# A change to a kernel

A Trainium2 kernel in Tile. Each change is traced through the code before it is run; then its result is given, and at the end why.

## The inputs

From the reference program:

~~~python
D_MODEL = 2048
BATCH = 1
SEQ = 512
DEPTH = 1
GLA_HEADS = 4
GLA_DK = D_MODEL // 2 // GLA_HEADS
GLA_DV = D_MODEL // GLA_HEADS
GLA_GATE_RANK = 16
GLA_GATE_NORM = 16.0
GDN_HEADS = 16
GDN_DK = D_MODEL // GDN_HEADS
GDN_DV = D_MODEL // GDN_HEADS
CONV_K = 4
CHUNK = 64
N_BRANCH = 2
BRANCH_W = D_MODEL
NORM_EPS = 1e-6
LN_EPS = 1e-5
DEEPNORM_ALPHA = (2 * DEPTH) ** 0.25
DEEPNORM_BETA = (8 * DEPTH) ** -0.25
GLA_QK = GLA_HEADS * GLA_DK
GLA_V = GLA_HEADS * GLA_DV
GDN_QK = GDN_HEADS * GDN_DK
GDN_V = GDN_HEADS * GDN_DV
IN_SPLITS = (GLA_QK, GLA_QK, GLA_V, GLA_V, GLA_GATE_RANK,
             GDN_QK, GDN_QK, GDN_V, GDN_V, GDN_HEADS, GDN_HEADS,
             N_BRANCH * D_MODEL)
IN_IS_VALUE = (False, False, True, False, False,
               False, False, True, False, False, False,
               False)
IN_TOTAL = sum(IN_SPLITS)
CONV_CH = 2 * GDN_QK + GDN_V
kernel_name = "gla_gdn_gated_parallel_deepnorm_adaln"
_first_inputs = setup_inputs
~~~

The reference program's inputs, by name, type and shape:

~~~text
x: float32 [1, 512, 2048]
c: float32 [1, 2048]
w_ada: float32 [1, 2048, 6144]
b_ada: float32 [1, 6144]
w_in: float32 [1, 2048, 18480]
w_gk2: float32 [1, 16, 1024]
b_gk2: float32 [1, 1024]
conv_w: float32 [1, 4, 6144]
a_log: float32 [1, 16]
dt_bias: float32 [1, 16]
gla_norm_w: float32 [1, 512]
gdn_norm_w: float32 [1, 128]
w_branch: float32 [1, 2, 2048, 2048]
w_out: float32 [1, 2048, 2048]
ln_g: float32 [1, 2048]
ln_b: float32 [1, 2048]
~~~

## The kernel

This version passes the check below. Parts that the changes do not touch are left out, as marked.

~~~python
import math
from contextlib import ExitStack
import concourse.bass as bass
import concourse.tile as tile
from concourse import mybir
from concourse._compat import with_exitstack
F32 = mybir.dt.float32
F32R = mybir.dt.float32r
U8 = mybir.dt.uint8
AF = mybir.ActivationFunctionType
ALU = mybir.AluOpType
AX = mybir.AxisListType
PSUM = bass.MemoryType.PSUM
DRAM = bass.MemoryType.DRAM
P = 128
T = 512
D = 2048
KT = D // P
NC = T // P
HL = 4
HD = 16
BB = 16
NORM_EPS = 1e-6
LN_EPS = 1e-5
ALPHA = 2.0 ** 0.25
CST = 16512
@with_exitstack
def hybrid_layer(ctx, tc, io, out):
    nc = tc.nc
    V, S, G, PE = nc.vector, nc.scalar, nc.gpsimd, nc.tensor
    cst = ctx.enter_context(tc.tile_pool(name="cst", bufs=1))
    wp = ctx.enter_context(tc.tile_pool(name="wp", bufs=2))
    actp = ctx.enter_context(tc.tile_pool(name="actp", bufs=32))
    mgp = ctx.enter_context(tc.tile_pool(name="mgp", bufs=2))
    psp = ctx.enter_context(tc.tile_pool(name="psp", bufs=3, space=PSUM))
    psm = ctx.enter_context(tc.tile_pool(name="psm", bufs=4, space=PSUM))
    pso = ctx.enter_context(tc.tile_pool(name="pso", bufs=1, space=PSUM))
    drp = ctx.enter_context(tc.tile_pool(name="drp", bufs=1, space=DRAM))
    def cload(name, shape, dt=F32):
        t = cst.tile(shape, dt, name=name)
        G.dma_start(t, io[name])
        return t
    ident = cload("ident", [P, P])
    lmask = cst.tile([P, 3, P], F32, name="lmask")
    G.dma_start(lmask, io["lmask"][:, 4:7])
    lmask8 = cst.tile([P, 7, P], U8, name="lmask8")
    with tc.tile_pool(name="lm", bufs=1) as lmp:
        lm = lmp.tile([P, 7, P], F32, name="lm")
        G.dma_start(lm, io["lmask"])
        V.tensor_copy(lmask8, lm)
    bmask = cload("bmask", [P, P // BB, BB])
    ident16 = cload("ident16", [P, BB, BB])
    ones = cst.tile([P, P], F32, name="ones")
    V.memset(ones, 1.0)
    rmask = cst.tile([P, NC, P], F32, name="rmask")
# ... lines 56 to 63 left out
    hwgla = cst.tile([P, 4], F32, name="hwgla")
    V.tensor_scalar(hwgla, wgla, 0.5, None, ALU.mult)
    hwgdn = cst.tile([P, 1], F32, name="hwgdn")
    V.tensor_scalar(hwgdn, wgdn, 0.5, None, ALU.mult)
    bada1 = cst.tile([P, 16], F32, name="bada1")
    V.tensor_scalar(bada1, bada[:, 16:32], 1.0, None, ALU.add)
    hbgate = cst.tile([P, 16], F32, name="hbgate")
    V.tensor_scalar(hbgate, bada[:, 32:48], 0.5, None, ALU.mult)
    acc_ss = cst.tile([P, 48], F32, name="acc_ss")
    cb_eps4 = cst.tile([P, 1], F32, name="cb_eps4")
# ... lines 74 to 81 stand in the diff
    for u in upad:
        V.memset(u[:, 0:3], 0.0)
    d_sm = drp.tile([2, HD, T], F32, name="d_sm")
    d_u = drp.tile([HD, NC, CST], F32, name="d_u")
    d_t = drp.tile([2, HD, NC * P, BB], F32, name="d_t")
    d_yg = drp.tile([KT, P, T], F32, name="d_yg")
    d_yl = drp.tile([KT, P, T], F32, name="d_yl")
# ... lines 89 to 104 stand in the diff
        lo = pool.tile([P, T], F32R, name=f"{tag}l", tag=tag, bufs=32)
        V.tensor_tensor(lo, src, hi.bitcast(F32), ALU.subtract)
        return hi, lo
    def mm3(ps, wh, wl, ah, al, start, stop):
# ... lines 109 to 128 stand in the diff
                for c in range(NC):
                    a = slice(c * P, (c + 1) * P)
                    ah, al = act[kt]
                    PE.matmul(pss[c], ah[:, a], hi[:, w], start=kt == 0, stop=False)
# ... lines 133 to 144 stand in the diff
                    for n in range(2):
                        w = slice(n * T, (n + 1) * T)
                        ps = pss[c, 2 * n2 + n]
                        PE.matmul(ps, ah[:, a], hi[:, w], start=kt == 0, stop=False)
# ... lines 149 to 154 stand in the diff
        th = pool.tile([P, D], F32, name="cth")
        S.activation(th, cb, AF.Tanh, scale=0.5)
        cs2 = pool.tile([P, D], F32, name="cs2")
        V.scalar_tensor_tensor(cs2, th, 1.0, cb, ALU.add, ALU.mult)
        return cs2, th
    def ada_dot(pool, cs2, junk, j):
        wt = pool.tile([P, D], F32, name="wada", bufs=4)
        nc.sync.dma_start(wt, io["wada"][j])
        V.scalar_tensor_tensor(junk, wt, 1.0, cs2, ALU.mult, ALU.mult,
                               accum_out=acc_ss[:, j:j + 1])
    h = []
    def eight():
        ps = [psp.tile([P, T], F32, name="pj") for _ in range(3)]
        ps += [pso.tile([P, T], F32, name="ot")]
        return ps + [psm.tile([P, T], F32, name="ms") for _ in range(4)]
    with tc.tile_pool(name="ada", bufs=1) as adp:
# ... lines 171 to 173 left out
        def make_h(kt):
            ada_dot(adp, cs2, junk, kt)
            ada_dot(adp, cs2, junk, KT + kt)
            xt = adp.tile([P, T], F32, name="xt", bufs=2)
            nc.sync.dma_start(xt, io["xT"][kt])
            V.tensor_scalar(scs[:, kt:kt + 1], acc_ss[:, kt:kt + 1], 0.5,
                            bada[:, kt:kt + 1], ALU.mult, ALU.add)
            V.tensor_scalar(scs[:, 16 + kt:17 + kt], acc_ss[:, 16 + kt:17 + kt], 0.5,
                            bada1[:, kt:kt + 1], ALU.mult, ALU.add)
            hf = adp.tile([P, T], F32, name="hf", bufs=2)
# ... lines 184 to 191 stand in the diff
        HK = KT // 2
# ... lines 193 to 213 stand in the diff
                V.tensor_tensor(ps[j], ps[j], part[:, j], ALU.add)
                first.append(ps[j])
            else:
                V.tensor_tensor(part[:, j], ps[j], part[:, j], ALU.add)
# ... lines 218 to 228 stand in the diff
    hb = cst.tile([P, NC, HD], F32, name="hb")
    neb = cst.tile([P, NC, HD], F32, name="neb")
    with tc.tile_pool(name="small", bufs=1) as smp:
        S.copy(lrT, sm[0:16])
        smt = smp.tile([P, T], F32, name="smt")
        G.memset(smt, 0.0)
        t1 = smp.tile([P, T], F32, name="t1")
        t2 = smp.tile([P, T], F32, name="t2")
        b = slice(32, 48)
        a = slice(64, 80)
        S.activation(t1[b], sm[b], AF.Tanh, scale=0.5)
        V.tensor_scalar(smt[b], t1[b], 0.5, 0.5, ALU.mult, ALU.add)
        S.activation(t1[a], sm[a], AF.Abs, bias=prm[a, 0:1])
        S.activation(t1[a], t1[a], AF.Exp, scale=-1.0)
        S.activation(t1[a], t1[a], AF.Ln, bias=1.0)
        V.tensor_scalar(t2[a], sm[a], prm[a, 0:1], 0.0, ALU.add, ALU.max)
        V.tensor_tensor(t2[a], t2[a], t1[a], ALU.add)
        ea = smp.tile([P, 1], F32, name="ea")
        S.activation(ea[a], prm[a, 1:2], AF.Exp)
        V.tensor_scalar(t2[a], t2[a], ea[a], -1.0, ALU.mult, ALU.mult)
        V.tensor_tensor_scan(smt[a], rmask.rearrange("p c t -> p (c t)")[a], t2[a], 0.0,
                             ALU.mult, ALU.add)
        G.dma_start(d_sm[0], smt[b])
        G.dma_start(d_sm[1], smt[a])
        pt = psm.tile([P, NC, P], F32, name="ms")
        for c in range(NC):
            PE.transpose(pt[:, c], smt[:, c * P:(c + 1) * P], ident)
        S.copy(colT, pt)
        eT = smp.tile([P, NC, HD], F32, name="eT")
# ... lines 258 to 269 stand in the diff
                w = convw[:, wi]
                S.activation(ac, ps, AF.Copy, scale=w[:, 3:4])
                for j in range(3):
                    V.scalar_tensor_tensor(ac, u[:, j:j + T], w[:, j:j + 1], ac,
                                           ALU.mult, ALU.add)
# ... lines 275 to 305 stand in the diff
                G.dma_start(bB, d_sm[0, hd:hd + 1].partition_broadcast(P))
                dm = gp.tile([P, NC, P], F32, name="dm")
                V.tensor_tensor(dm, c4(cB),
                                colT[:, :, 64 + hd:65 + hd].broadcast_to([P, NC, P]),
                                ALU.subtract)
                G.affine_select(out=dm, in_=dm, pattern=[[0, NC], [1, P]],
                                compare_op=ALU.is_ge, fill=-1.0e30, base=0,
                                channel_multiplier=-1)
# ... lines 314 to 359 stand in the diff
                        ti[:, 0:i, 0:i].rearrange("p j k -> p k j"),
# ... lines 361 to 372 stand in the diff
                        full.rearrange("p c (b k) -> p c b k", k=BB),
                        cm.unsqueeze(2).broadcast_to([P, NC, P // BB, BB]),
# ... lines 375 to 421 stand in the diff
                        sn = gp.tile([P, P], F32, name="st", bufs=3)
                        if c == 0:
                            V.tensor_copy(sn, pu)
                        else:
# ... lines 426 to 448 stand in the diff
            G.dma_start(wgk2, io["wgk2"])
            for hd in range(HL):
                q = lp.tile([P, 2, T], F32, name="q")
# ... lines 452 to 460 stand in the diff
                    PE.matmul(pg, wgk2[:, j * P:(j + 1) * P], lrT, start=True, stop=True)
                    t1 = lp.tile([P, T], F32, name="t1")
                    S.activation(t1, pg, AF.Abs, bias=bgk2[:, j:j + 1])
                    S.activation(t1, t1, AF.Exp, scale=-1.0)
                    S.activation(t1, t1, AF.Ln, bias=1.0)
                    t2 = lp.tile([P, T], F32, name="t2")
                    V.tensor_scalar(t2, pg, bgk2[:, j:j + 1], 0.0, ALU.add, ALU.min)
# ... lines 468 to 474 stand in the diff
                at = lp.tile([P, NC, T], F32, name="at")
                pa = psm.tile([P, NC, P], F32, name="ms")
                for c in range(NC):
                    for i in range(2):
                        a = slice(c * P, (c + 1) * P)
                        PE.matmul(pa[:, c], k[:, i, a], q[:, i, a], start=i == 0, stop=i == 1)
                V.tensor_tensor(at[:, :, 0:P], pa, ident.unsqueeze(1).broadcast_to([P, NC, P]),
                                ALU.mult)
                for lv in range(7):
                    B = 1 << lv
# ... lines 485 to 487 left out
                    ref = cv[:, :, 0, B - 1:B].broadcast_to([P, T // B, B])
                    e = lp.tile([P, 2, T], F32, name="e", bufs=2)
                    ev = blocks(e)
                    V.tensor_tensor(ev[:, :, 0], ref, cv[:, :, 0], ALU.subtract)
                    V.tensor_tensor(ev[:, :, 1], cv[:, :, 1], ref, ALU.subtract)
                    S.activation(e, e, AF.Exp, scale=1.0 / 16.0)
                    V.tensor_tensor(ev[:, :, 0], ev[:, :, 0], blocks(k)[:, :, 0], ALU.mult)
                    V.tensor_tensor(ev[:, :, 1], ev[:, :, 1], blocks(q)[:, :, 1], ALU.mult)
                    pl = psm.tile([P, NC, P], F32, name="ms")
                    for c in range(NC):
                        for i in range(2):
                            a = slice(c * P, (c + 1) * P)
                            PE.matmul(pl[:, c], e[:, i, a], e[:, i, a], start=i == 0, stop=i == 1)
                    V.copy_predicated(at[:, :, 0:P],
                                      lmask8[:, lv:lv + 1].broadcast_to([P, NC, P]), pl)
                F = lp.tile([P, 2, T], F32, name="F")
                S.activation(F, cum, AF.Exp, scale=1.0 / 16.0)
                Gt = lp.tile([P, 2, T], F32, name="Gt")
                c8 = cum.rearrange("p i (c t) -> p (i c) t", t=P)
                V.tensor_tensor(Gt.rearrange("p i (c t) -> p (i c) t", t=P),
                                c8[:, :, P - 1:P].broadcast_to([P, 2 * NC, P]), c8, ALU.subtract)
                S.activation(Gt, Gt, AF.Exp, scale=1.0 / 16.0)
# ... lines 510 to 518 left out
                S.copy(q3[:, :, 0:P], qf[:, :, 2 * P:3 * P])
                px = psm.tile([P, NC, P], F32, name="ms")
                for i in range(2):
                    PE.matmul(px[:, 1], Gt[:, i, 0:P], qf[:, i, P:2 * P], start=i == 0, stop=i == 1)
                for i in range(2):
                    PE.matmul(px[:, 2:4].rearrange("p c t -> p (c t)"), k0[:, i], q3[:, i],
                              start=i == 0, stop=i == 1)
                S.copy(at[:, 0, P:], px[:, 1:4].rearrange("p c t -> p (c t)"))
                px = psm.tile([P, NC, P], F32, name="ms")
                for i in range(2):
                    PE.matmul(px[:, 0:2].rearrange("p c t -> p (c t)"), Gt[:, i, P:2 * P], q3[:, i],
                              start=i == 0, stop=i == 1)
                for i in range(2):
                    PE.matmul(px[:, 2], Gt[:, i, 2 * P:3 * P], qf[:, i, 3 * P:], start=i == 0,
                              stop=i == 1)
                S.copy(at[:, 1, P:3 * P], px[:, 0:2].rearrange("p c t -> p (c t)"))
                S.copy(at[:, 2, P:2 * P], px[:, 2])
                of = lp.tile([P, 4, T], F32, name="of")
                sqs = []
                for j in range(4):
                    po = psm.tile([P, T], F32, name="ms")
                    for c in range(NC):
                        PE.matmul(po[:, c * P:], v[:, c, j * P:(j + 1) * P], at[:, c, 0:T - c * P],
                                  start=c == 0, stop=c == NC - 1)
                    S.copy(of[:, j], po)
                    sq = lp.tile([P, T], F32, name="sq", bufs=4)
                    S.activation(sq, of[:, j], AF.Square)
                    sqs.append(sq)
                ps = psm.tile([P, T], F32, name="ms")
                for j in range(4):
                    PE.matmul(ps, ones, sqs[j], start=j == 0, stop=j == 3)
# ... lines 550 to 556 stand in the diff
                    V.tensor_tensor(of[:, j], of[:, j], rn, ALU.mult)
                    V.scalar_tensor_tensor(of[:, j], of[:, j], hwgla[:, j:j + 1], th,
# ... lines 559 to 569 stand in the diff
            ada_dot(adp, cs2, junk, 32 + j)
# ... lines 571 to 577 stand in the diff
            raw = bp.tile([P, T], F32, name="yraw", bufs=2)
# ... lines 579 to 594 stand in the diff
            G.dma_start(d_m[j], mj)
# ... lines 596 to 602 stand in the diff
            t = bp.tile([P, T], F32, name="mt", bufs=2)
            V.scalar_tensor_tensor(t, g, 1.0, ps, ALU.add, ALU.mult)
            V.tensor_tensor(t, t, mj, ALU.add)
            mg.append(split_act(t, bp, "y"))
        rows = {}
        for name, src in (("gate", d_gate.rearrange("j p -> (j p)").unsqueeze(0)),
                          ("ln_g", io["ln_g"]), ("ln_b", io["ln_b"])):
            for n in range(4):
                t = actp.tile([P, T], F32, name="act")
                G.dma_start(t, src[:, n * T:(n + 1) * T].partition_broadcast(P))
                rows[name, n] = t
        for half in range(2):
# ... lines 615 to 621 stand in the diff
                    rows_c = slice((c0 + c) * P, (c0 + c + 1) * P)
                    G.dma_start(x, io["x"][rows_c, n * T:(n + 1) * T])
                    rc = actp.tile([P, T], F32, name="act")
                    V.tensor_tensor(rc, pss[c, n], rows["gate", n], ALU.mult)
                    V.scalar_tensor_tensor(rc, x, ALPHA, rc, ALU.mult, ALU.add)
                    V.bn_stats(stats[c][:, n], rc)
                    r[c, n] = rc
            for c in range(2):
                mv = bp.tile([P, 2], F32, name="mv", bufs=2)
                V.bn_aggr(mv, stats[c].rearrange("p a b -> p (a b)"))
                rs = bp.tile([P, 1], F32, name="rs", bufs=2)
                rsqrt_into(rs, mv[:, 1:2], cb_ln)
                nm = bp.tile([P, 1], F32, name="nm", bufs=2)
                V.scalar_tensor_tensor(nm, mv[:, 0:1], -1.0, rs, ALU.mult, ALU.mult)
                for n in range(4):
                    S.activation(r[c, n], r[c, n], AF.Identity, scale=rs, bias=nm)
                    V.tensor_tensor(r[c, n], r[c, n], rows["ln_g", n], ALU.mult)
                    (G if n % 4 == 1 else V).tensor_tensor(r[c, n], r[c, n], rows["ln_b", n],
                                                           ALU.add)
                    nc.sync.dma_start(
                        out[(c0 + c) * P:(c0 + c + 1) * P, n * T:(n + 1) * T], r[c, n])
def _layout(inputs):
    import numpy as np
    f = {k: np.asarray(v) for k, v in inputs.items()}
    w = f["w_in"][0]
    offs = np.cumsum([0, 1024, 1024, 2048, 2048, 16, 2048, 2048, 2048, 2048, 16, 16, 4096])
    seg = [w[:, offs[i]:offs[i + 1]] for i in range(12)]
    lq, lk, lv, lg, lr, dq, dk, dv, dz, db, da, mg = seg
    def colt(a):
        n = a.shape[1] // P
        return np.ascontiguousarray(
            a.reshape(2, 8, P, n, P).transpose(3, 0, 2, 1, 4)).reshape(n, 2, P, 1024)
    def rowt(a):
        n = a.shape[1] // T
        return np.ascontiguousarray(
            a.reshape(8, 2, P, n, T).transpose(3, 0, 2, 1, 4)).reshape(n, 8, P, 1024)
    small = np.zeros((D, P), np.float32)
# ... lines 659 to 665 stand in the diff
    prm[64:80, 1] = f["a_log"][0]
    s = np.arange(P)
    lm = np.zeros((P, 7, P), np.float32)
    for l in range(7):
        B = 1 << l
        same = (s[:, None] // (2 * B)) == (s[None, :] // (2 * B))
        lm[:, l] = same & (s[:, None] % (2 * B) < B) & (s[None, :] % (2 * B) >= B)
    bm = np.zeros((P, P // BB, BB), np.float32)
    bm[s, s // BB] = 1.0
    return {
        "ident": np.eye(P, dtype=np.float32),
        "lmask": lm,
        "bmask": bm,
        "ident16": np.ascontiguousarray(
            np.broadcast_to(np.eye(BB, dtype=np.float32), (P, BB, BB))),
        "x": f["x"][0],
        "xT": np.ascontiguousarray(f["x"][0].T).reshape(KT, P, T),
        "c": f["c"],
        "wada": np.ascontiguousarray(f["w_ada"][0].T).reshape(48, P, D),
        "bada": np.ascontiguousarray(f["b_ada"][0].reshape(48, P).T),
        "wfirst": first.reshape(KT, P, 1024),
        "wearly": np.ascontiguousarray(mg[:, :8 * P]).reshape(KT, P, 1024),
        "wqkv": colt(qkv[:, 3 * P:]),
        "wz": colt(dz),
        "wlq": colt(lq),
        "wlk": colt(lk),
        "wlv": rowt(lv),
        "wlg": colt(lg),
        "wmg": colt(mg[:, 12 * P:]),
        "wbr": np.concatenate([colt(f["w_branch"][0, 0]), colt(f["w_branch"][0, 1])]),
        "wout": np.ascontiguousarray(
            f["w_out"][0].reshape(KT, P, 2, 1024).transpose(0, 2, 1, 3)),
        "convw": np.ascontiguousarray(f["conv_w"][0].reshape(4, 48, P).transpose(2, 1, 0)),
        "prm": prm,
        "wgk2": f["w_gk2"][0],
        "bgk2": np.ascontiguousarray(f["b_gk2"][0].reshape(8, P).T),
        "wgla": np.ascontiguousarray(f["gla_norm_w"][0].reshape(4, P).T),
        "wgdn": np.ascontiguousarray(f["gdn_norm_w"][0].reshape(1, P).T),
# ... lines 704 to 706 left out
def kernel(**inputs):
    import numpy as np
# ... lines 709 to 711 left out
    arrays = {f"in_{k}_dram": np.ascontiguousarray(v) for k, v in _layout(inputs).items()}
    io = {k[3:-5]: nc.dram_tensor(k, v.shape, mybir.dt.from_np(v.dtype), kind="ExternalInput").ap()
          for k, v in arrays.items()}
    out = nc.dram_tensor("out_dram", (T, D), F32, kind="ExternalOutput").ap()
    with tile.TileContext(nc) as tc:
        hybrid_layer(tc, io, out)
    res = run(nc, [arrays], core_ids=[0])
    return res.results[0]["out_dram"].reshape(1, T, D)
~~~

## The check

Each version is built for the chip and then run in the instruction-level simulator with its race detector on. The run must end, and the outputs must be finite and agree with the reference within bounds. A version can fail by a data race, a semaphore race, a deadlock, NaN or inf, wrong values, a read of memory that it has not written, or a refusal by the build. The simulator fills memory that was never written with NaN and refuses most reads of bytes that still belong to an earlier tile. Tile gives a tile its slot at its first write; tiles of one tag take their slots in the order in which the code first writes them, while other ready work may be reordered; a deadlock over slots is found when the kernel is built.

## Change 1, to the kernel above

~~~diff
--- before.py
+++ after.py
@@ -74,8 +74,10 @@
     V.memset(cb_eps4, 4 * NORM_EPS)
     cb_eps = cst.tile([P, 1], F32, name="cb_eps")
     V.memset(cb_eps, NORM_EPS)
-    cb_q = cst.tile([P, 1], F32, name="cb_q")
-    V.memset(cb_q, -0.5 * math.log(P))
+    cb_epsq = cst.tile([P, 1], F32, name="cb_epsq")
+    V.memset(cb_epsq, 4 * P * NORM_EPS * NORM_EPS)
+    onesr = cst.tile([P, P], F32R, name="onesr")
+    V.memset(onesr.bitcast(F32), 1.0)
     cb_ln = cst.tile([P, 1], F32, name="cb_ln")
     V.memset(cb_ln, LN_EPS)
     upad = [cst.tile([P, T + 3], F32, name=f"upad{i}") for i in range(2)]
@@ -89,16 +91,20 @@
     d_mg = drp.tile([2 * KT, P, T], F32, name="d_mg")
     d_m = drp.tile([KT, P, T], F32, name="d_m")
     d_gate = drp.tile([KT, P], F32, name="d_gate")
-    def split(raw, lo_eng=None):
-        hi = wp.tile([P, 1024], F32R, name="whi", bufs=3)
-        S.copy(hi, raw)
-        lo = wp.tile([P, 1024], F32R, name="wlo", bufs=3)
-        (lo_eng or V).tensor_tensor(lo, raw, hi.bitcast(F32), ALU.subtract)
-        return hi, lo
-    def wload(src, lo_eng=None):
-        raw = wp.tile([P, 1024], F32, name="wraw", bufs=3)
-        nc.sync.dma_start(raw, src)
-        return split(raw, lo_eng)
+    units = []
+    ready = []
+    AHEAD = 3
+    def unit():
+        while units and len(ready) < AHEAD:
+            src = units.pop(0)
+            raw = wp.tile([P, 1024], F32, name="wraw", bufs=3)
+            nc.sync.dma_start(raw, src)
+            hi = wp.tile([P, 1024], F32R, name="whi", bufs=AHEAD)
+            S.copy(hi, raw)
+            lo = wp.tile([P, 1024], F32R, name="wlo", bufs=AHEAD)
+            V.tensor_tensor(lo, raw, hi.bitcast(F32), ALU.subtract)
+            ready.append((hi, lo))
+        return ready.pop(0)
     def split_act(src, pool, tag):
         hi = pool.tile([P, T], F32R, name=f"{tag}h", tag=tag, bufs=32)
         S.copy(hi, src)
@@ -109,20 +115,24 @@
         PE.matmul(ps, wh, ah, start=start, stop=False)
         PE.matmul(ps, wl, ah, start=False, stop=False)
         PE.matmul(ps, wh, al, start=False, stop=stop)
-    def proj_col(src, act):
+    def col_steps(act):
         ps = psp.tile([P, T], F32, name="pj")
         for half in range(2):
-            hi, lo = wload(src[half])
+            hi, lo = unit()
             for kk in range(8):
                 kt = half * 8 + kk
                 c = slice(kk * P, (kk + 1) * P)
                 mm3(ps, hi[:, c], lo[:, c], act[kt][0], act[kt][1], kt == 0, kt == KT - 1)
+                yield ps
+    def proj_col(act):
+        for ps in col_steps(act):
+            pass
         return ps
-    def proj_row(src, act):
+    def proj_row(act):
         pss = [psp.tile([P, T], F32, name="pj") for _ in range(3)]
         pss.append(pso.tile([P, T], F32, name="ot"))
         for u in range(8):
-            hi, lo = wload(src[u])
+            hi, lo = unit()
             for k2 in range(2):
                 kt = 2 * u + k2
                 w = slice(k2 * T, (k2 + 1) * T)
@@ -133,12 +143,12 @@
                     PE.matmul(pss[c], ah[:, a], lo[:, w], start=False, stop=False)
                     PE.matmul(pss[c], al[:, a], hi[:, w], start=False, stop=kt == KT - 1)
         return pss
-    def proj_rows(src, act, c0):
+    def proj_rows(act, c0):
         banks = eight()
         pss = {(c, n): banks[4 * c + n] for c in range(2) for n in range(4)}
         for kt in range(KT):
             for n2 in range(2):
-                hi, lo = wload(src[kt, n2])
+                hi, lo = unit()
                 for c in range(2):
                     a = slice((c0 + c) * P, (c0 + c + 1) * P)
                     ah, al = act[kt]
@@ -149,6 +159,28 @@
                         PE.matmul(ps, ah[:, a], lo[:, w], start=False, stop=False)
                         PE.matmul(ps, al[:, a], hi[:, w], start=False, stop=kt == KT - 1)
         return pss
+    NMF = 6
+    units += [io["wfirst"][kt] for kt in range(KT // 2)]
+    units += [io["wearly"][kt] for kt in range(KT)]
+    units += [io["wfirst"][kt] for kt in range(KT // 2, KT)]
+    def use(src, tiles, per=2):
+        for j in tiles:
+            units.extend(src[j, u] for u in range(per))
+    for hd in range(1, HD):
+        use(io["wqkv"], range(3 * hd - 3, 3 * hd))
+        use(io["wz"], [hd - 1])
+    use(io["wz"], [HD - 1])
+    use(io["wmg"], range(NMF))
+    for hd in range(HL):
+        for i in range(2):
+            use(io["wlq"], [2 * hd + i])
+            use(io["wlk"], [2 * hd + i])
+        use(io["wlv"], [hd], 8)
+        use(io["wlg"], range(4 * hd, 4 * hd + 4))
+    use(io["wmg"], range(NMF, 20))
+    use(io["wbr"], range(2 * KT))
+    for half in range(2):
+        use(io["wout"], range(KT))
     def silu_c(pool):
         cb = pool.tile([P, D], F32, name="wada", bufs=4)
         G.dma_start(cb, io["c"].partition_broadcast(P))
@@ -184,8 +216,8 @@
             V.tensor_scalar(hf, xt, scs[:, 16 + kt:17 + kt], scs[:, kt:kt + 1],
                             ALU.mult, ALU.add)
             h.append(split_act(hf, actp, "act"))
-        def eight_mm(ps, src, kt, start, stop, lo_eng=None):
-            hi, lo = wload(src[kt], lo_eng)
+        def eight_mm(ps, kt, start, stop):
+            hi, lo = unit()
             for j in range(8):
                 c = slice(j * P, (j + 1) * P)
                 mm3(ps[j], hi[:, c], lo[:, c], h[kt][0], h[kt][1], start, stop)
@@ -193,21 +225,21 @@
         ps = eight()
         for kt in range(HK):
             make_h(kt)
-            eight_mm(ps, io["wfirst"], kt, kt == 0, kt == HK - 1, G)
+            eight_mm(ps, kt, kt == 0, kt == HK - 1)
         for j in range(8):
             S.copy(part[:, j], ps[j])
         ps = eight()
         for kt in range(KT):
             if kt < HK:
                 make_h(HK + kt)
-            eight_mm(ps, io["wearly"], kt, kt == 0, kt == KT - 1, G if kt < HK else V)
+            eight_mm(ps, kt, kt == 0, kt == KT - 1)
         for j in range(8):
             th = mgp.tile([P, T], F32, name="mth")
             S.activation(th, ps[j], AF.Tanh, scale=0.5)
             G.dma_start(d_mg[j], th)
         ps = eight()
         for kt in range(HK, KT):
-            eight_mm(ps, io["wfirst"], kt, kt == HK, kt == KT - 1)
+            eight_mm(ps, kt, kt == HK, kt == KT - 1)
         first = []
         for j in range(8):
             if j < 4:
@@ -218,11 +250,6 @@
                 th = mgp.tile([P, T], F32, name="mth")
                 S.activation(th, part[:, j], AF.Tanh, scale=0.5)
                 G.dma_start(d_mg[4 + j], th)
-    def merge_tile(j):
-        ps = proj_col(io["wmg"][j - 12], h)
-        th = mgp.tile([P, T], F32, name="mth")
-        S.activation(th, ps, AF.Tanh, scale=0.5)
-        G.dma_start(d_mg[j], th)
     sm = first[0]
     lrT = cst.tile([16, T], F32, name="lrT")
     colT = cst.tile([P, NC, P], F32, name="colT")
@@ -258,12 +285,53 @@
         S.activation(eT, colT[:, :, 64:80], AF.Exp)
         V.scalar_tensor_tensor(neb, eT, -1.0, colT[:, :, 32:48], ALU.mult, ALU.mult)
         V.tensor_scalar(hb, colT[:, :, 32:48], 0.5, None, ALU.mult)
+    L_CONV, L_SOLVE, L_STEP = 7.0, 25.0, 1.3
     def rsqrt_into(dst, ps, bias, scale=1.0, ebias=0.0):
         S.activation(dst, ps, AF.Ln, bias=bias, scale=scale)
         S.activation(dst, dst, AF.Exp, scale=-0.5, bias=ebias)
+    class Event:
+        def __init__(self):
+            self.at = None
+    def interleave(chains, filler, clock):
+        live = [[c, 0.0, None, 0.0] for c in chains]
+        while live:
+            best = None
+            for ch in live:
+                if ch[2] is not None:
+                    if ch[2].at is None:
+                        continue
+                    ch[1], ch[2] = max(clock[0], ch[2].at + ch[3]), None
+                if best is None or ch[1] < best[1]:
+                    best = ch
+            go = next((ch for ch in live if ch[2] is None and ch[1] <= clock[0]), None)
+            if go is None:
+                if next(filler, None) is not None:
+                    continue
+                assert best is not None
+                go = best
+                clock[0] = max(clock[0], go[1])
+            said = next(go[0], None)
+            if said is None:
+                live.remove(go)
+            elif isinstance(said, tuple):
+                go[2], go[3] = said
+            else:
+                go[1] = clock[0] + said
     def gdn_all():
+        clock = [0.0]
+        def spent(us):
+            clock[0] += us
+        def c4(ap):
+            return ap.rearrange("p (c t) -> p c t", t=P)
         with tc.tile_pool(name="gdn", bufs=2) as gp:
-            def conv(ps, wi):
+            conved = {(hd, x): Event() for hd in range(HD) for x in "kqv"}
+            gated = [Event() for _ in range(HD)]
+            solved = [Event() for _ in range(HD)]
+            ended = [Event() for _ in range(HD)]
+            prepared = [Event() for _ in range(HD)]
+            val = {}
+            def conv(ps, hd, x):
+                wi = hd + HD * "qkv".index(x)
                 u = upad[wi % 2]
                 S.copy(u[:, 3:], ps)
                 ac = gp.tile([P, T], F32, name="ac", bufs=3)
@@ -275,31 +343,39 @@
                 th = gp.tile([P, T], F32, name="th", bufs=1)
                 S.activation(th, ac, AF.Tanh, scale=0.5)
                 V.scalar_tensor_tensor(ac, th, 1.0, ac, ALU.add, ALU.mult)
-                return ac
-            def l2norm(dst, s2, ebias):
-                sq = gp.tile([P, T], F32, name="sq")
-                S.activation(sq, s2, AF.Square)
+                val[hd, x] = ac
+                conved[hd, x].at = clock[0]
+            def gate(ps, hd):
+                zs = gp.tile([P, T], F32, name="zs", bufs=2)
+                S.activation(zs, ps, AF.Tanh, scale=0.5)
+                V.scalar_tensor_tensor(zs, zs, 1.0, ps, ALU.add, ALU.mult)
+                val[hd, "z"] = zs
+                gated[hd].at = clock[0]
+            def stream():
+                todo = []
+                for hd in range(1, HD):
+                    todo += [(conv, hd, x) for x in "kqv"] + [(gate, hd - 1)]
+                todo += [(gate, HD - 1)] + [(merge_store, 12 + j) for j in range(NMF)]
+                for f, *args in todo:
+                    for ps in col_steps(h):
+                        spent(0.65)
+                        yield True
+                    f(ps, *args)
+            def sumsq(sq):
+                hi = gp.tile([P, T], F32R, name="sqh", bufs=1)
+                S.copy(hi, sq)
+                lo = gp.tile([P, T], F32R, name="sql", bufs=1)
+                V.tensor_tensor(lo, sq, hi.bitcast(F32), ALU.subtract)
+                return hi, lo
+            def ones_mm(parts):
                 ps = psm.tile([P, T], F32, name="ms")
-                PE.matmul(ps, ones, sq, start=True, stop=True)
-                rn = gp.tile([P, T], F32, name="rn")
-                rsqrt_into(rn, ps, cb_eps4, ebias=ebias)
-                V.tensor_tensor(dst, s2, rn, ALU.mult)
-            def col(hd, which):
-                i = hd * 3 + which
-                if i < 3:
-                    return first[1 + i]
-                return proj_col(io["wqkv"][i - 3], h)
-            def c4(ap):
-                return ap.rearrange("p (c t) -> p c t", t=P)
-            def c1(ap):
-                return ap.rearrange("p c t -> p (c t)")
+                PE.matmul(ps, onesr, parts[0], start=True, stop=False)
+                PE.matmul(ps, onesr, parts[1], start=False, stop=True)
+                spent(0.43)
+                return ps
             def prepare(hd):
-                kq = gp.tile([P, 2, T], F32, name="kq")
-                s2 = conv(col(hd, 0), hd)
-                l2norm(kq[:, 1], s2, cb_q)
-                s2 = conv(col(hd, 1), HD + hd)
-                l2norm(kq[:, 0], s2, 0.0)
-                sv = conv(col(hd, 2), 2 * HD + hd)
+                if hd >= 2:
+                    yield prepared[hd - 1], 0.0
                 cB = gp.tile([P, T], F32, name="cB", bufs=1)
                 G.dma_start(cB, d_sm[1, hd:hd + 1].partition_broadcast(P))
                 bB = gp.tile([P, T], F32, name="bB", bufs=1)
@@ -314,46 +390,73 @@
                 S.activation(dm, dm, AF.Exp)
                 eB = gp.tile([P, T], F32, name="eB", bufs=1)
                 S.activation(eB, cB, AF.Exp)
-                gl = gp.tile([P, NC], F32, name="gl")
+                gl = gp.tile([P, NC], F32, name="gl", bufs=3)
                 V.tensor_copy(gl, c4(eB)[:, :, P - 1])
+                yield conved[hd, "k"], L_CONV
+                s2 = val[hd, "k"]
+                sq = gp.tile([P, T], F32, name="sq", bufs=1)
+                S.activation(sq, s2, AF.Square)
+                parts = sumsq(sq)
+                yield 2.0
+                ps = ones_mm(parts)
+                rn = gp.tile([P, T], F32, name="rn", bufs=1)
+                rsqrt_into(rn, ps, cb_eps4)
+                if hd >= 3:
+                    yield ended[hd - 3], 0.0
+                kn = gp.tile([P, T], F32, name="kn", bufs=3)
+                V.tensor_tensor(kn, s2, rn, ALU.mult)
+                yield 4.0
+                pkk = psm.tile([P, NC, P], F32, name="ms")
+                pk = psm.tile([P, NC, P], F32, name="ms")
+                for c in range(NC):
+                    a = slice(c * P, (c + 1) * P)
+                    PE.matmul(pkk[:, c], kn[:, a], kn[:, a], start=True, stop=True)
+                for c in range(NC):
+                    PE.transpose(pk[:, c], kn[:, c * P:(c + 1) * P], ident)
+                spent(1.3)
+                um = gp.tile([P, NC, P], F32, name="um")
+                V.tensor_tensor(um, pkk, dm, ALU.mult)
+                V.tensor_tensor(um, um, c4(bB), ALU.mult)
+                G.dma_start(d_u[hd, :, 0:P * P].rearrange("c (s t) -> s c t", t=P), um)
+                kd = gp.tile([P, NC, P], F32, name="kd", bufs=3)
+                V.tensor_tensor(kd, pk, dm[:, :, P - 1:P].broadcast_to([P, NC, P]), ALU.mult)
+                val[hd] = dict(kn=kn, kd=kd, um=um, gl=gl)
+                solve(hd)
+                yield conved[hd, "q"], L_CONV
+                if hd >= 2:
+                    yield ended[hd - 2], 0.0
+                s2 = val[hd, "q"]
+                sqq = gp.tile([P, T], F32, name="sqq")
+                S.activation(sqq, s2, AF.Square, scale=P * math.sqrt(NORM_EPS))
+                pqk = psm.tile([P, NC, P], F32, name="ms")
+                for c in range(NC):
+                    a = slice(c * P, (c + 1) * P)
+                    PE.matmul(pqk[:, c], kn[:, a], s2[:, a], start=True, stop=True)
+                spent(0.87)
+                qd = gp.tile([P, NC, P], F32, name="qd")
+                V.tensor_tensor(qd, pqk, dm, ALU.mult)
+                qe = gp.tile([P, T], F32, name="qe")
+                V.tensor_tensor(qe, s2, eB, ALU.mult)
+                val[hd].update(qd=qd, qe=qe, sqq=sqq)
+                yield conved[hd, "v"], L_CONV
+                sv = val[hd, "v"]
                 pv = psm.tile([P, NC, P], F32, name="ms")
                 for c in range(NC):
                     PE.transpose(pv[:, c], sv[:, c * P:(c + 1) * P], ident)
+                spent(0.43)
                 vb = gp.tile([P, NC, P], F32, name="vb")
                 V.tensor_tensor(vb, pv, hb[:, :, hd:hd + 1].broadcast_to([P, NC, P]), ALU.mult)
-                pk = psm.tile([P, NC, P], F32, name="ms")
-                for c in range(NC):
-                    PE.transpose(pk[:, c], kq[:, 0, c * P:(c + 1) * P], ident)
-                kd = gp.tile([P, NC, P], F32, name="kd")
-                V.tensor_tensor(kd, pk, dm[:, :, P - 1:P].broadcast_to([P, NC, P]), ALU.mult)
-                pkk = psm.tile([P, NC, P], F32, name="ms")
-                for c in range(NC):
-                    a = slice(c * P, (c + 1) * P)
-                    PE.matmul(pkk[:, c], kq[:, 0, a], kq[:, 0, a], start=True, stop=True)
-                um = gp.tile([P, NC, P], F32, name="um")
-                V.tensor_tensor(um, pkk, dm, ALU.mult)
-                V.tensor_tensor(um, um, c4(bB), ALU.mult)
-                pqk = psm.tile([P, NC, P], F32, name="ms")
-                for c in range(NC):
-                    a = slice(c * P, (c + 1) * P)
-                    PE.matmul(pqk[:, c], kq[:, 0, a], kq[:, 1, a], start=True, stop=True)
-                qd = gp.tile([P, NC, P], F32, name="qd")
-                V.tensor_tensor(qd, pqk, dm, ALU.mult)
-                V.tensor_tensor(kq[:, 1], kq[:, 1], eB, ALU.mult)
-                G.dma_start(d_u[hd, :, 0:P * P].rearrange("c (s t) -> s c t", t=P), um)
-                return kq, vb, kd, um, qd, gl
-            def finish(hd, kq, vb, kd, um, qd, gl):
-                pz = proj_col(io["wz"][hd], h)
-                zs = gp.tile([P, T], F32, name="zs")
-                S.activation(zs, pz, AF.Tanh, scale=0.5)
-                V.scalar_tensor_tensor(zs, zs, 1.0, pz, ALU.add, ALU.mult)
+                val[hd]["vb"] = vb
+                prepared[hd].at = clock[0]
+            def solve(hd):
+                um = val[hd]["um"]
                 NI = NC * P // BB
-                mi = gp.tile([NI, BB, BB], F32, name="mi")
+                mi = gp.tile([NI, BB, BB], F32, name="mi", bufs=1)
                 blk = d_u[hd].rearrange("c x -> (c x)").rearrange("(i x) -> i x", x=P * BB + BB)
                 G.dma_start(mi, blk[:, 0:P * BB].rearrange("i (s t) -> i s t", t=P)[:, :, 0:BB])
-                ti = gp.tile([NI, BB, BB], F32, name="ti")
+                ti = gp.tile([NI, BB, BB], F32, name="ti", bufs=1)
                 V.tensor_copy(ti, ident16[0:NI])
-                tmp = gp.tile([NI, BB, BB], F32, name="tmp")
+                tmp = gp.tile([NI, BB, BB], F32, name="tmp", bufs=1)
                 for i in range(1, BB):
                     V.tensor_tensor(
                         tmp[:, 0:i, 0:i],
@@ -361,12 +464,12 @@
                         mi[:, 0:i, i:i + 1].rearrange("p j o -> p o j").broadcast_to([NI, i, i]),
                         ALU.mult)
                     V.tensor_reduce(ti[:, i, 0:i], tmp[:, 0:i, 0:i], AX.X, ALU.add, negate=True)
-                vi = gp.tile([NI, BB, BB], F32, name="vi")
+                vi = gp.tile([NI, BB, BB], F32, name="vi", bufs=1)
                 V.tensor_copy(vi, ti.rearrange("p i k -> p k i"))
                 lev = []
                 for n, src in ((0, ti), (1, vi)):
                     G.dma_start(d_t[n, hd].rearrange("(i r) k -> i r k", r=BB), src)
-                    cm = gp.tile([P, NC, BB], F32, name=f"cm{n}")
+                    cm = gp.tile([P, NC, BB], F32, name=f"cm{n}", bufs=1)
                     G.dma_start(cm, d_t[n, hd].rearrange("(c p) k -> p c k", p=P))
                     full = gp.tile([P, NC, P], F32, name=f"lv{n}")
                     V.tensor_tensor(
@@ -375,47 +478,65 @@
                         bmask.unsqueeze(1).broadcast_to([P, NC, P // BB, BB]),
                         ALU.mult)
                     lev.append(full)
-                tl, vl = lev
+                val[hd]["lev"] = lev
+                solved[hd].at = clock[0]
+            def finish(hd):
+                yield solved[hd], L_SOLVE
+                got = val[hd]
+                kn, kd, um = got["kn"], got["kd"], got["um"]
+                tl, vl = got["lev"]
                 for lv in (4, 5, 6):
-                    ul = gp.tile([P, NC, P], F32, name="ul", bufs=1)
-                    V.tensor_tensor(ul, um, lmask[:, lv - 4:lv - 3].broadcast_to([P, NC, P]), ALU.mult)
+                    ul = gp.tile([P, NC, P], F32, name="ul", bufs=2)
+                    V.tensor_tensor(ul, um, lmask[:, lv - 4:lv - 3].broadcast_to([P, NC, P]),
+                                    ALU.mult)
+                    yield 1.4
                     pz = psm.tile([P, NC, P], F32, name="ms")
                     for c in range(NC):
                         PE.matmul(pz[:, c], ul[:, c], tl[:, c], start=True, stop=True)
+                    spent(0.87)
                     zt = gp.tile([P, NC, P], F32, name="zt", bufs=1)
                     S.copy(zt, pz)
+                    yield 1.3
                     pv2 = psm.tile([P, NC, P], F32, name="ms")
                     for c in range(NC):
                         PE.matmul(pv2[:, c], zt[:, c], vl[:, c], start=True, stop=True)
+                    spent(0.87)
+                    vn = gp.tile([P, NC, P], F32, name="lv1")
+                    V.tensor_tensor(vn, vl, pv2, ALU.subtract)
                     if lv < 6:
                         pt2 = psm.tile([P, NC, P], F32, name="ms")
                         for c in range(NC):
                             PE.matmul(pt2[:, c], vl[:, c], zt[:, c], start=True, stop=True)
+                        spent(0.87)
                         tn = gp.tile([P, NC, P], F32, name="lv0")
                         V.tensor_tensor(tn, tl, pt2, ALU.subtract)
                         tl = tn
-                    vn = gp.tile([P, NC, P], F32, name="lv1")
-                    V.tensor_tensor(vn, vl, pv2, ALU.subtract)
                     vl = vn
+                yield prepared[hd], 1.5
+                vb, qd, qe, sqq = got["vb"], got["qd"], got["qe"], got["sqq"]
+                gl = got["gl"]
                 po = pso.tile([P, T], F32, name="ot")
                 st = None
                 for c in range(NC):
                     a = slice(c * P, (c + 1) * P)
                     if c == 0:
                         r = vb[:, 0]
+                        yield 1.5
                     else:
                         pr = psm.tile([P, P], F32, name="ms")
-                        PE.matmul(pr, kq[:, 0, a], st, start=True, stop=True)
+                        PE.matmul(pr, kn[:, a], st, start=True, stop=True)
+                        PE.matmul(po[:, a], st, qe[:, a], start=True, stop=False)
+                        spent(0.43)
                         r = gp.tile([P, P], F32, name="r")
                         V.scalar_tensor_tensor(r, pr, neb[:, c, hd:hd + 1], vb[:, c],
                                                ALU.mult, ALU.add)
+                        yield L_STEP
                     pn = psm.tile([P, P], F32, name="ms")
                     PE.matmul(pn, vl[:, c], r, start=True, stop=True)
+                    spent(0.22)
                     vnew = gp.tile([P, P], F32, name="vnew")
                     S.copy(vnew, pn)
-                    if c > 0:
-                        PE.matmul(po[:, a], st, kq[:, 1, a], start=True, stop=False)
-                    PE.matmul(po[:, a], vnew, qd[:, c], start=c == 0, stop=True)
+                    yield L_STEP
                     if c < NC - 1:
                         pu = psm.tile([P, P], F32, name="ms")
                         PE.matmul(pu, kd[:, c], vnew, start=True, stop=True)
@@ -426,23 +547,41 @@
                             V.scalar_tensor_tensor(sn, st, gl[:, c:c + 1], pu,
                                                    ALU.mult, ALU.add)
                         st = sn
+                    PE.matmul(po[:, a], vnew, qd[:, c], start=c == 0, stop=True)
+                    spent(0.43)
+                    if c < NC - 1:
+                        yield L_STEP
                 of = gp.tile([P, T], F32, name="of", bufs=1)
                 S.copy(of, po)
-                sq = gp.tile([P, T], F32, name="sq")
+                sq = gp.tile([P, T], F32, name="sq", bufs=1)
                 S.activation(sq, of, AF.Square)
-                ps = psm.tile([P, T], F32, name="ms")
-                PE.matmul(ps, ones, sq, start=True, stop=True)
-                rn = gp.tile([P, T], F32, name="rn")
-                rsqrt_into(rn, ps, cb_eps, scale=1.0 / P)
+                V.tensor_tensor(sq, sq, sqq, ALU.add)
+                parts = sumsq(sq)
+                yield 4.0
+                ps = ones_mm(parts)
+                yield gated[hd], 0.0
+                rn = gp.tile([P, T], F32, name="rn", bufs=1)
+                rsqrt_into(rn, ps, cb_epsq, scale=1.0 / P)
                 V.tensor_tensor(of, of, rn, ALU.mult)
-                V.scalar_tensor_tensor(of, of, hwgdn, zs, ALU.mult, ALU.mult)
+                V.scalar_tensor_tensor(of, of, hwgdn, val[hd, "z"], ALU.mult, ALU.mult)
                 G.dma_start(d_yg[hd], of)
-            ready = prepare(0)
+                ended[hd].at = clock[0]
+            for n, x in enumerate("kqv"):
+                conv(first[1 + n], 0, x)
+            chains = []
             for hd in range(HD):
-                now = ready
-                if hd + 1 < HD:
-                    ready = prepare(hd + 1)
-                finish(hd, *now)
+                chains += [finish(hd - 1)] * (hd > 0) + [prepare(hd)]
+            chains.append(finish(HD - 1))
+            filler = stream()
+            interleave(chains, filler, clock)
+            for _ in filler:
+                pass
+    def merge_store(ps, j):
+        th = mgp.tile([P, T], F32, name="mth")
+        S.activation(th, ps, AF.Tanh, scale=0.5)
+        G.dma_start(d_mg[j], th)
+    def merge_tile(j):
+        merge_store(proj_col(h), j)
     def gla_all():
         with tc.tile_pool(name="gla", bufs=1) as lp:
             wgk2 = lp.tile([16, 1024], F32, name="wgk2")
@@ -452,9 +591,9 @@
                 k = lp.tile([P, 2, T], F32, name="k")
                 cum = lp.tile([P, 2, T], F32, name="cum")
                 for i in range(2):
-                    S.activation(q[:, i], proj_col(io["wlq"][2 * hd + i], h), AF.Copy,
+                    S.activation(q[:, i], proj_col(h), AF.Copy,
                                  scale=1.0 / 16.0)
-                    S.copy(k[:, i], proj_col(io["wlk"][2 * hd + i], h))
+                    S.copy(k[:, i], proj_col(h))
                 for i in range(2):
                     j = 2 * hd + i
                     pg = psm.tile([P, T], F32, name="ms")
@@ -468,7 +607,7 @@
                     V.tensor_tensor(t2, t2, t1, ALU.subtract)
                     V.tensor_tensor_scan(cum[:, i], rmask.rearrange("p c t -> p (c t)"), t2, 0.0,
                                          ALU.mult, ALU.add)
-                psv = proj_row(io["wlv"][hd], h)
+                psv = proj_row(h)
                 v = lp.tile([P, NC, T], F32, name="v")
                 for c in range(NC):
                     S.copy(v[:, c], psv[c])
@@ -550,7 +689,7 @@
                 rn = lp.tile([P, T], F32, name="rn")
                 rsqrt_into(rn, ps, cb_eps, scale=1.0 / 512.0)
                 for j in range(4):
-                    pg = proj_col(io["wlg"][4 * hd + j], h)
+                    pg = proj_col(h)
                     th = lp.tile([P, T], F32, name="th", bufs=2)
                     S.activation(th, pg, AF.Tanh, scale=0.5)
                     V.scalar_tensor_tensor(th, th, 1.0, pg, ALU.add, ALU.mult)
@@ -559,11 +698,9 @@
                                            ALU.mult, ALU.mult)
                     G.dma_start(d_yl[4 * hd + j], of[:, j])
     gdn_all()
-    for j in range(12, 14):
-        merge_tile(j)
     gla_all()
+    NM = 12 + NMF
     with tc.tile_pool(name="ada2", bufs=1) as adp:
-        merge_tile(14)
         cs2, junk = silu_c(adp)
         gcol = adp.tile([P, 16], F32, name="gcol")
         for j in range(16):
@@ -571,7 +708,8 @@
             V.tensor_scalar(gcol[:, j:j + 1], acc_ss[:, 32 + j:33 + j], 0.25,
                             hbgate[:, j:j + 1], ALU.mult, ALU.add)
             if j % 2:
-                merge_tile(15 + j // 2)
+                merge_tile(NM)
+                NM += 1
         G.dma_start(d_gate.rearrange("j p -> p j"), gcol)
     with tc.tile_pool(name="br", bufs=1) as bp:
         def yload(src, pool, tag):
@@ -579,16 +717,18 @@
             G.dma_start(raw, src)
             return split_act(raw, pool, tag)
         yl = []
-        for j in range(23, 32):
-            merge_tile(j)
-            yl += [yload(d_yl[i], bp, "y") for i in range(2 * (j - 24), 2 * (j - 23)) if i >= 0]
+        for j in range(KT):
+            if NM < 32:
+                merge_tile(NM)
+                NM += 1
+            yl.append(yload(d_yl[j], bp, "y"))
         def gate_load(j):
             g = bp.tile([P, T], F32, name="gt", bufs=2)
             G.dma_start(g, d_mg[j])
             return g
         yg = []
         for j in range(KT):
-            ps = proj_col(io["wbr"][j], yl)
+            ps = proj_col(yl)
             g = gate_load(j)
             mj = bp.tile([P, T], F32, name="m", bufs=2)
             V.scalar_tensor_tensor(mj, g, 1.0, ps, ALU.add, ALU.mult)
@@ -596,7 +736,7 @@
             yg.append(yload(d_yg[j], actp, "act"))
         mg = []
         for j in range(KT):
-            ps = proj_col(io["wbr"][KT + j], yg)
+            ps = proj_col(yg)
             g = gate_load(KT + j)
             mj = bp.tile([P, T], F32, name="ma", bufs=2)
             G.dma_start(mj, d_m[j])
@@ -615,7 +755,7 @@
             c0 = 2 * half
             r = {}
             stats = [bp.tile([P, 4, 6], F32, name=f"bn{c}", bufs=2) for c in range(2)]
-            pss = proj_rows(io["wout"], mg, c0)
+            pss = proj_rows(mg, c0)
             for n in range(4):
                 for c in range(2):
                     x = bp.tile([P, T], F32, name="yraw", bufs=2)
@@ -659,7 +799,7 @@
     small[:, 0:16] = lr
     small[:, 32:48] = db
     small[:, 64:80] = da
-    qkv = np.stack([x.reshape(D, HD, P) for x in (dq, dk, dv)], axis=2).reshape(D, 48 * P)
+    qkv = np.stack([x.reshape(D, HD, P) for x in (dk, dq, dv)], axis=2).reshape(D, 48 * P)
     first = np.concatenate([small, qkv[:, :3 * P], mg[:, 8 * P:12 * P]], axis=1)
     prm = np.zeros((P, 2), np.float32)
     prm[64:80, 0] = f["dt_bias"][0]
~~~

### Trace

1. The diff, in order.
- Constants: `cb_q` goes; `cb_epsq` [128,1] and `onesr` [128,128] F32R arrive.
- `split`/`wload` become a queue, `units`/`ready`/`unit()`, over tags `wraw`, `whi`, `wlo` (3 slots each).
- `proj_col`, `proj_row`, `proj_rows`, `eight_mm` lose their source argument; the `units` list fixes the order.
- `interleave` and `Event` decide the order in which generator chains emit instructions, on an estimated clock.
- `conv`, `gate`, `stream`, `prepare`, `solve`, `finish` are rewritten; several `gdn` tags get new `bufs`; `full` moves into `solve` with `name=f"lv{n}"`.
- The q norm is folded into the final norm through `sqq`.
- Merge tiles are renumbered with `NM`; the host swaps to `(dk, dq, dv)`.

2. Weight order. The first phase pops 8 `wfirst`, 16 `wearly`, 8 `wfirst`, as the three `eight_mm` loops do. The stream takes three `wqkv` tiles and one `wz` for each head 1 to 15, then `wz[15]`, then `wmg` 0 to 5. GLA takes q, k, q, k, eight `wlv` units, four `wlg`. Merges 18 to 25 run in `ada2` (8) and 26 to 31 in `br` (6), together `wmg` 6 to 19. Then come `wbr` 0 to 31 and `wout` twice. Orders agree.

3. `unit()` slots. Trip 1 writes three units and pops one. Trip 2 writes a fourth `whi`, which needs unit 1 released; the matmuls of unit 1 were all emitted before that call. The last trips find `units` empty and drain `ready`. This closes.

4. Head order. `first[1 + n]` is paired with `"kqv"`, matching the host swap, while `wi = hd + HD * "qkv".index(x)` keeps the q,k,v order of `convw`. Good.

5. Norm algebra. The unscaled q is larger by m = sqrt(128 (ss + 4 eps)), so eps must become eps·128·(ss + 4 eps). `sqq` is (128 sqrt(eps) s2)²; summed and scaled by 1/128 it gives 128·eps·ss. `cb_epsq` is 4·128·eps². The sum agrees. Does anything read `onesr` unwritten? `V.memset(onesr.bitcast(F32), 1.0)` writes all of it. Whether the build accepts an F32R operand written through an F32 view, the Trainium skill does not say.

6. Chains emit out of head order, so each tag must be tested for a new tile first written before the old tile's readers. `prepare` waits on `prepared[hd-1]` only for `hd >= 2`, so heads 0 and 1 both start. At clock 0, prepare(0) emits `cB, bB, dm, eB, gl` and waits to 7.0. finish(0) waits on `solved[0]`. prepare(1) emits its own `bB` and `eB` (1 slot each). Can that lock? `bB(1)` waits for um(0), and `eB(1)` for qe(0); neither needs anything of head 1. Other ready work can go past, so these two close.

7. The clock for heads 0 and 1, at 0.65 per filler step:
- 11 steps reach 7.15; prepare(0) emits `sq` and sleeps to 9.15.
- At 9.75 it runs `ones_mm` (10.18) and sleeps to 14.18.
- Step 16 ends at 10.83; the next call runs conv k1, so `conved[1,"k"].at` = 10.83. prepare(1) is then due at 17.83.
- At 14.73 prepare(0) spends 1.3, giving 16.03, and calls `solve(0)`: `solved[0].at` = 16.03. finish(0) is due at 16.03 + 25 = 41.03.
- prepare(0) goes on through q (16.9) and v (17.33) and ends.
- prepare(1) runs at 17.98, sleeps to 19.98, runs at 20.58 (21.01 after `ones_mm`), sleeps to 25.01, runs at 25.56, and at 26.86 calls `solve(1)`.
So `solve(1)` is emitted about 14 units before finish(0) passes its first yield. No event holds it back: the `ended` waits begin at hd 3 for `kn` and at hd 2 for q.

8. Which tags does `solve` hold for `finish`? `full = gp.tile([P, NC, P], F32, name=f"lv{n}")` has no `bufs`, and the pool says `bufs=2`. Tags `lv0` and `lv1` therefore have two slots each, shared with `tn` and `vn`. First writes on `lv1` in code order: full(0) from solve(0), full(1) from solve(1), then `vn` of finish(0) at level 4.

9. Can that `vn` get a slot? Its first write is `V.tensor_tensor(vn, vl, pv2, ALU.subtract)`, where `vl` is full(0). That instruction is itself an accessor of full(0), so full(0) cannot be released before it runs. The other slot holds full(1), whose accessors are in finish(1), including its own `vn` subtract. That one needs a slot of the same tag and is first written later. So vn(0) waits for full(0) or full(1); full(0) waits for vn(0); full(1) waits for vn(1), which is behind vn(0). The cycle is closed and no reordering of other work opens it. Tag `lv0` repeats it with `V.tensor_tensor(tn, tl, pt2, ALU.subtract)`.

10. Could the earlier form lock likewise? There `full` was made inside `finish`, with only one head's pair live: full took one slot, the first `tn` the other, and the next level reused full's slot. Middle heads in the new form are further apart: four tiles of 16 steps cost 41.6 before other PE time, and finish needs about 25 + 16. The start is the exception, because head 0's conv is done at clock 0 and k1 follows at 10.83.

11. Remaining places. `zt` has one slot, and finish(0) and finish(1) may overlap; its readers need only `ms` slots, of which there are four, so this alone need not lock. `mi`, `ti`, `vi`, `cm` have one slot each but `solve` emits without a yield, so their readers precede the next head's writes. `gl`, `kd`, `kn` have three and follow the `ended` waits.

12. Forecast: the slot cycle on `lv0`/`lv1` for heads 0 and 1 follows from the printed constants on every schedule, and the build should find it before any simulation. The possible refusal of `onesr` is a weaker concern. A deadlock is expected.

Verdict before the run: it deadlocks (chance of passing: 5 in 100).

### Result

The version deadlocked.

~~~text
DeadlockException: Deadlock detected!
Tile bB_2633 (needed by I-2634, InstDMACopy from kernel.py::382) is waiting for a slot of tag 'bB' (without tag= or offset=, a tile's tag is its name) of pool 'gdn' (bufs=1); all of that tag's slots are held by bB_2006.
Tile cB_3142 (needed by I-3143, InstDMACopy from kernel.py::380) is waiting for a slot of tag 'cB' (without tag= or offset=, a tile's tag is its name) of pool 'gdn' (bufs=1); all of that tag's slots are held by cB_2631.
Tile eB_2641 (needed by I-2642, InstActivation from kernel.py::392) is waiting for a slot of tag 'eB' (without tag= or offset=, a tile's tag is its name) of pool 'gdn' (bufs=1); all of that tag's slots are held by eB_2014.
Tile ul_2088 (needed by I-2089, InstTensorTensor from kernel.py::490) is waiting for a slot of tag 'ul' (without tag= or offset=, a tile's tag is its name) of pool 'gdn' (bufs=2); all of that tag's slots are held by ul_2038, ul_2086.
Tile ti_2927 (needed by I-2928, InstTensorCopy from kernel.py::458) is waiting for a slot of tag 'ti' (without tag= or offset=, a tile's tag is its name) of pool 'gdn' (bufs=1); all of that tag's slots are held by ti_2423.
Tile lv0_2036 (needed by I-2037, InstTensorTensor from kernel.py::512) is waiting for a slot of tag 'lv0' (without tag= or offset=, a tile's tag is its name) of pool 'gdn' (bufs=2); all of that tag's slots are held by lv0_1717, lv0_1870.
Tile lv1_2029 (needed by I-2030, InstTensorTensor from kernel.py::505) is waiting for a slot of tag 'lv1' (without tag= or offset=, a tile's tag is its name) of pool 'gdn' (bufs=2); all of that tag's slots are held by lv1_1722, lv1_1875.
Tile qe_2549 (needed by I-2550, InstTensorTensor from kernel.py::439) is waiting for a slot of tag 'qe' (without tag= or offset=, a tile's tag is its name) of pool 'gdn' (bufs=2); all of that tag's slots are held by qe_1733, qe_1913.
[cut]
~~~

## Trying a fix

Step 9 stands: `lv1_2029` and `lv0_2036` are its `vn` and `tn`, blocked by `lv1_1722`/`lv1_1875` and `lv0_1717`/`lv0_1870`. Building `full` in `finish` and chaining `finish` by `ended` stops both overlaps. `sqh`/`sql` have the same slip: `finish` moves to tag `ul`.

~~~diff
--- before.py
+++ after.py
@@ -362,8 +362,8 @@
                         yield True
                     f(ps, *args)
-            def sumsq(sq):
-                hi = gp.tile([P, T], F32R, name="sqh", bufs=1)
+            def sumsq(sq, htag="sqh", ltag="sql", bufs=1):
+                hi = gp.tile([P, T], F32R, name="sqh", tag=htag, bufs=bufs)
                 S.copy(hi, sq)
-                lo = gp.tile([P, T], F32R, name="sql", bufs=1)
+                lo = gp.tile([P, T], F32R, name="sql", tag=ltag, bufs=bufs)
                 V.tensor_tensor(lo, sq, hi.bitcast(F32), ALU.subtract)
                 return hi, lo
@@ -472,4 +472,15 @@
                     cm = gp.tile([P, NC, BB], F32, name=f"cm{n}", bufs=1)
                     G.dma_start(cm, d_t[n, hd].rearrange("(c p) k -> p c k", p=P))
+                    lev.append(cm)
+                val[hd]["lev"] = lev
+                solved[hd].at = clock[0]
+            def finish(hd):
+                yield solved[hd], L_SOLVE
+                if hd > 0:
+                    yield ended[hd - 1], 0.0
+                got = val[hd]
+                kn, kd, um = got["kn"], got["kd"], got["um"]
+                lev = []
+                for n, cm in enumerate(got["lev"]):
                     full = gp.tile([P, NC, P], F32, name=f"lv{n}")
                     V.tensor_tensor(
@@ -479,11 +490,5 @@
                         ALU.mult)
                     lev.append(full)
-                val[hd]["lev"] = lev
-                solved[hd].at = clock[0]
-            def finish(hd):
-                yield solved[hd], L_SOLVE
-                got = val[hd]
-                kn, kd, um = got["kn"], got["kd"], got["um"]
-                tl, vl = got["lev"]
+                tl, vl = lev
                 for lv in (4, 5, 6):
                     ul = gp.tile([P, NC, P], F32, name="ul", bufs=2)
@@ -557,5 +562,5 @@
                 S.activation(sq, of, AF.Square)
                 V.tensor_tensor(sq, sq, sqq, ALU.add)
-                parts = sumsq(sq)
+                parts = sumsq(sq, "ul", "ul", 2)
                 yield 4.0
                 ps = ones_mm(parts)
~~~

Only one head at a time now holds `lv0`, `lv1`, `ul`, `zt`, `vnew` and `ot`, so two slots serve each level. `cm(1)` waits for `full(0)`, which needs nothing of head 1, and the `ended` waits form no cycle. No slot is added, so the space total stays. Left are the F32 view of `onesr`, never yet simulated, and the folded norm's values; a pass is likelier than not. Chance of passing: 73 in 100.

The patched version passed the check.

The run confirms that the patched version builds and passes the check; it was not run on a chip. The patch cures the fault but orders more than that needs: the `ended` wait gives up every overlap of two heads' `finish` chains. It orders emission, so a head's last tile may still hold a slot of "`lv0`, `lv1`" when the next head's `full` is written, against "Only one head at a time". No run tested the `sqh`/`sql` hunks alone, so neither that slip nor their need is proven. It would not be "the same slip" either: `S.copy(hi, sq)` reads no earlier tile of its tag, so a cycle there would have to pass through another tag, such as `ms`.

## Why change 1 failed

The deciding rule is Tile's slot rule as the check states it: tiles of one tag are first written in code order, so no reordering lets a later tile pass an earlier one that waits. A tile that the waiting write itself reads cannot be the one that frees the slot.

Before the change `full` was written inside `finish`, just before the levels that read it, and the heads' `finish` calls ran one after another.

On a chip. The build stops while the instructions are being ordered, so no program exists and nothing reaches a chip.

The trace in hindsight. Steps 8 and 9 decided it, with the order from step 7; the `lv0` and `lv1` lines of the message and the patched run bear them out.

Step 10 is loose: "The start is the exception" was never shown. No event in the failing version puts the `full` of a head after the levels of the head before, for any head; only the estimated clock spaces them. The patched version adds the `ended` wait for every head from 1 on; whether later heads would lock was not run.

The doubt in step 5 about `V.memset(onesr.bitcast(F32), 1.0)` is settled for this check: the patch leaves the line and the patched version passed. Step 11's `zt` keeps its one slot there too, but the `ended` wait now keeps the `finish` chains apart, so its overlap was not tested. No step named here rested on left-out lines.

To carry over. When a tile's first write moves from a consumer chain into a producer that can run ahead, count the live tiles of its tag across all heads that can be in flight. Then check whether the last use of a tile that holds a slot needs, directly or through other tiles, a tile of the same tag that is still waiting for one. A write that reads the earlier tile is the shortest such case.
